# A change to a kernel

A Trainium2 kernel in Tile. Each change is traced through the code before it is run; then its result is given, and at the end why.

## The inputs

From the reference program:

~~~python
D_MODEL = 1024
BATCH = 1
SEQ = 256
DEPTH = 1
SSM_WIDTH = D_MODEL
SSM_GROUP = 16
SSM_GROUPS = SSM_WIDTH // SSM_GROUP
SSM_STATE = 64
SSM_CHUNK = 128
DT_MIN = 1e-3
DT_MAX = 1e-1
HEAD_DIM = 64
HEADS_PER_GROUP = D_MODEL // 128
DILATED_GROUPS = ((128, 1), (512, 4), (2048, 16))
N_DIL = len(DILATED_GROUPS)
ATTN_WIDTH = HEADS_PER_GROUP * HEAD_DIM
QKV_WIDTH = N_DIL * ATTN_WIDTH
ROPE_DIM = HEAD_DIM // 4
ROPE_THETA = 500000.0
Q_BLOCK = 128
NEG_INF = -1e30
EPS = 1e-6
SPLITS = (SSM_WIDTH, SSM_WIDTH, QKV_WIDTH, QKV_WIDTH, QKV_WIDTH, ATTN_WIDTH, D_MODEL, D_MODEL)
IN_WIDTH = sum(SPLITS)
HG_HEADS = 4
HG_DK = 128
HG_DV = 128
HG_WIDTH = HG_HEADS * HG_DK
HG_CHUNK = 64
DA_HEADS = 4
DA_HEAD = 64
DA_VDIM = 2 * DA_HEAD
DA_QK_WIDTH = DA_HEADS * 2 * DA_HEAD
DA_WIDTH = DA_HEADS * DA_VDIM
ROPE_THETA_2 = 10000.0
N_GROUPS = 4
EXPERTS_PER_GROUP = 8
N_EXPERTS = N_GROUPS * EXPERTS_PER_GROUP
TOP_K = 2
D_FF_EXPERT = 512
MOE_BLOCK = 128
def setup_inputs(seed=0):
    out = dict(first_inputs(seed))
    for name, value in second_inputs(seed + 1).items():
        if name != "x":
            out[name + "_2"] = value
    return out
def setup_inputs(seed=0):
    import zlib
    import numpy as np
    out = dict(_drawn_inputs(seed))
    spreads = {}
    factors = {'norm_w': 3.113,
     'lam_re': 200.0,
     'lam_im': 2.731,
     'b_re': 2.885,
     'b_im': 4.164,
     'c_im': 2.961,
     'q_norm_w': 3.795,
     'k_norm_w': 4.434,
     'hg_out_norm_2': 28.88,
     'da_k_norm_2': 15.481,
     'da_out_norm_2': 107.351,
     'b_router_group_2': 29.112,
     'b_router_expert_2': 31.856,
     'norm_mix_2': 2.956,
     'da_q_norm_2': 4.734,
     'norm_moe_2': 7.776}
    for name, (base, spread) in spreads.items():
        noise = np.random.default_rng([zlib.crc32(name.encode()), seed]).standard_normal(out[name].shape)
        drawn = base * np.exp(spread * noise) if base else spread * noise
        out[name] = __import__('jax').numpy.asarray(drawn.astype(out[name].dtype))
    for name, factor in factors.items():
        out[name] = (out[name] * factor).astype(out[name].dtype)
    return out
~~~

## The kernel

This version passes the check below. Parts that the changes do not touch are left out, as marked.

~~~python
import math
from collections import deque
import numpy as np
import concourse.bass as bass
import concourse.tile as tile
from concourse import mybir
F32 = mybir.dt.float32
F32R = mybir.dt.float32r
I32 = mybir.dt.int32
AF = mybir.ActivationFunctionType
ALU = mybir.AluOpType
AX = mybir.AxisListType.X
PSUM = bass.MemoryType.PSUM
T = 256
DM = 1024
# ... lines 16 to 35 left out
C_KEEP = _columns(C_OFF, [("ident", 128), ("iota", 256), ("rev", 8), ("tok", 2)])
# ... lines 37 to 75 left out
class Heap:
# ... lines 77 to 85 left out
    def alloc(self, *shape, must=True, top=False, low=False):
        size = int(np.prod(shape))
        nu = -(-size // self.UNIT)
        if self.minor is not None and nu <= 4:
            b = self.minor.alloc(*shape, must=False)
            if b is not None:
                return b
        step = 8 if nu >= 8 else self.step
        best = None
        aligned = (top or low) and nu >= 16
        starts = range((self.n - nu) % 16 if aligned else 0, self.n - nu + 1, 16 if aligned else step)
        for s in starts:
            if any(self.used[s:s + nu]):
                continue
            key = -s if top else s if low else (s + nu > self.soft, max(self.freed[s:s + nu]), s)
            if best is None or key < best[0]:
                best = (key, s)
        if best is None:
            if must:
                raise RuntimeError(f"heap full: {size} of {sum(not u for u in self.used) * self.UNIT} free")
            return None
        s = best[1]
        for i in range(s, s + nu):
            self.used[i] = True
        self.peak = max(self.peak, sum(self.used))
        return Buf(self, s, nu, shape, size)
# ... lines 112 to 115 left out
class Slots:
# ... lines 117 to 133 left out
    def alloc(self, *shape, must=True, top=False, low=False, dt=F32R):
        size = int(np.prod(shape))
        nu = -(-size // Heap.UNIT)
        best = None
        for i, (o, n) in enumerate(zip(self.first, self.sizes)):
            if self.dt[i] != dt and any(self.used[o:o + n]):
                continue
            for s in range(o, o + n - nu + 1, min(nu, 8)):
                if any(self.used[s:s + nu]):
                    continue
                key = (0 if low else self.dt[i] != dt, 0 if low else max(self.freed[s:s + nu]), s)
                if best is None or key < best[0]:
                    best = (key, i, s)
        if best is None:
            if must:
                raise RuntimeError(f"slots full: {size}")
            return None
        _, i, s = best
        self.make(i, dt)
        for u in range(s, s + nu):
            self.used[u] = True
        self.peak = max(self.peak, sum(self.used))
        return Buf(self, s, nu, shape, size)
# ... lines 157 to 176 left out
    def free(self):
        h = self.heap
        h.clock += 1
        for i in range(self.s, self.s + self.nu):
            assert h.used[i]
            h.used[i] = False
            h.freed[i] = h.clock
# ... lines 184 to 195 left out
class Kernel:
    def __init__(self, tc, I, out, dbg=None, cap=CAP, stop=None):
        self.tc, self.nc, self.I, self.out, self.dbg, self.cap, self.stop = tc, tc.nc, I, out, dbg, cap, stop
        nc = self.nc
        self.V, self.A, self.G, self.PE = nc.vector, nc.scalar, nc.gpsimd, nc.tensor
# ... lines 201 to 204 left out
        (eng or self.V).tensor_tensor(out=out, in0=a, in1=b, op=op)
    def mul(self, out, a, b, eng=None):
        self.tt(out, a, b, ALU.mult, eng)
    def add(self, out, a, b, eng=None):
        self.tt(out, a, b, ALU.add, eng)
    def sub(self, out, a, b, eng=None):
        self.tt(out, a, b, ALU.subtract, eng)
    def ts(self, out, a, s1, op0, s2=None, op1=None, eng=None):
        kw = dict(op1=op1) if op1 is not None else {}
        (eng or self.V).tensor_scalar(out=out, in0=a, scalar1=s1, scalar2=s2, op0=op0, **kw)
    def stt(self, out, a, s, b, op0, op1):
        self.V.scalar_tensor_tensor(out=out, in0=a, scalar=s, in1=b, op0=op0, op1=op1)
    def act(self, out, a, func, **kw):
        self.A.activation(out, a, func, **kw)
    def small(self, *shape, name="sm"):
        return self.ring.take(*shape)
    def psum(self, kind, *shape):
        n = int(np.prod(shape))
        t = self.pp.tile([128, n], F32, name=kind, tag=kind)
        return shaped(t, shape)
# ... lines 225 to 244 left out
    def exp_small(self, out, x):
        n = x.shape[1]
        xc = self.small(n, name="exc")
        self.ts(xc, x, 88.0, ALU.min, -87.0, ALU.max)
        k = self.small(n, name="exk")
        self.ts(k, xc, 1.4426950408889634, ALU.mult, MAGIC, ALU.add)
        self.ts(k, k, -MAGIC, ALU.add)
        r = self.small(n, name="exr")
        self.stt(r, k, -LN2_1, xc, ALU.mult, ALU.add)
        self.stt(r, k, -LN2_2, r, ALU.mult, ALU.add)
        p = self.small(n, name="exp")
        self.ts(p, r, 1.0 / 40320, ALU.mult)
        for c in (5040.0, 720.0, 120.0, 24.0, 6.0, 2.0, 1.0):
            self.stt(p, p, 1.0 / c, r, ALU.add, ALU.mult)
        e = self.small(n, name="exe")
        self.ts(e.bitcast(I32), k, 127.0, ALU.add, 8388608.0, ALU.mult)
        self.stt(out, p, 1.0, e, ALU.add, ALU.mult)
    def sincos(self, cos, sin, x):
        n = x.shape[1]
        k = self.small(n, name="sck")
        self.ts(k, x, INV2PI, ALU.mult, MAGIC, ALU.add)
        self.ts(k, k, -MAGIC, ALU.add)
        r = self.small(n, name="scr")
        self.stt(r, k, -TWO_PI_1, x, ALU.mult, ALU.add)
        self.stt(r, k, -TWO_PI_2, r, ALU.mult, ALU.add)
        self.stt(r, k, -TWO_PI_3, r, ALU.mult, ALU.add)
        self.ts(r, r, PI_IN, ALU.min, -PI_IN, ALU.max)
        self.act(sin, r, AF.Sin)
        a = self.small(n, name="sca")
        self.stt(a, r, -1.0, r, ALU.mult, ALU.min)
# ... lines 275 to 277 left out
    def cmul(self, ore, oim, ar, ai, br, bi, t, eng=None, imneg=False):
# ... lines 279 to 281 left out
        self.sub(ore, t1, t2, eng)
        self.mul(t1, ar, bi, eng)
        self.mul(t2, ai, br, eng)
        self.add(oim, t1, t2, eng)
    def stream(self, order):
# ... lines 287 to 307 stand in the diff
        self.lo_n = getattr(self, "lo_n", 0) + 1
        return self.G if (self.lo_n * self.pool_num) % self.pool_den < self.pool_num else self.V
    def next_weights(self, key):
        while not self.ready:
            if not self.loaded:
                self.pull_load()
            self.pull_split()
        k2, hi, lo = self.ready.popleft()
        assert k2 == key, (k2, key)
        return hi, lo
    def advance(self):
        for _ in range(2):
            while len(self.loaded) < self.depth_load and self.wq:
                self.pull_load()
            while len(self.ready) < self.depth_split and self.loaded:
                self.pull_split()
    def prefetch(self):
        self.pf_due += self.pf_rate
        if not self.wq and self.WR not in self.mheaps:
            self.mheaps.append(self.WR)
        while self.pf_due >= 1:
            if len(self.mw) >= self.pf_limit:
                self.pf_due = 1.0
# ... lines 331 to 351 stand in the diff
            if h == 0 and k == 8:
                self.side_run()
        self.prefetch()
        evac(ps)
        self.side_run()
    def run_mid(self, n):
        while self.mid and n:
            self.mid.pop(0)()
            n -= 1
    def side_add(self, gen, rate):
        self.side.append([gen, rate, 0.0])
    def side_run(self, part=0.5):
        for s in list(self.side):
            s[2] += s[1] * part
            while s[2] > 0:
# ... lines 367 to 371 left out
                if n is None:
                    break
                s[2] -= n
    def side_drain(self, gen):
        for s in list(self.side):
            if s[0] is gen:
                for _ in gen:
                    pass
                self.side.remove(s)
    def raw_T(self, x, c, wcol, hi, lo):
        ps = self.psum("s", 2, 2, 128)
        for j in range(2):
            kk = 2 * c + j
            for tb in range(2):
                self.PE.transpose(ps[:, j, tb], x[:, tb, kk * 128:(kk + 1) * 128], self.ident)
        for j in range(2):
            kk = 2 * c + j
            w, p = wcol[:, kk:kk + 1], ps[:, j].rearrange("p a b -> p (a b)")
            self.act(hi[:, kk], p, AF.Copy, scale=w)
            self.stt(lo[:, kk], p, w, hi[:, kk].bitcast(F32), ALU.mult, ALU.subtract)
    def token_scale(self, ss, name):
        ms = self.small(2, name="ms")
# ... lines 394 to 399 stand in the diff
        ps = self.psum("s", 256)
        self.PE.matmul(ps, self.con("ones"), d.ap.rearrange("p a b -> p (a b)"), start=True, stop=True)
        d.free()
        self.rows = self.FS.alloc(256)
        self.act(self.rows.ap, ps, AF.Copy)
    def scaled(self, out, ps):
        self.mul(out, ps, bc(self.rows.ap, 1, 2))
    def scaled_tok(self, out, ps):
        for tb in range(2):
            self.act(out[:, tb], ps[:, tb], AF.Copy, scale=self.rstd[:, tb:tb + 1])
    def silu2(self, out, ps):
        t = self.E.alloc(2, 256)
        self.scaled(out, ps)
        self.act(t.ap, out, AF.Tanh, scale=0.5)
        self.stt(out, t.ap, 1.0, out, ALU.add, ALU.mult)
        t.free()
    def tanh_half(self, out, ps):
        self.scaled(out, ps)
        self.act(out, out, AF.Tanh, scale=0.5)
    def split(self, hi, lo, x):
        self.act(hi, x, AF.Copy)
        self.sub(lo, x, hi.bitcast(F32))
    def ssm_tables(self):
        p, s = self.par, self.small
# ... lines 424 to 504 left out
        F = self.F
# ... lines 506 to 514 left out
    def ssm(self, u2, uT):
        tb, V, G, PE = self.tabs, self.V, self.G, self.PE
        F = self.F
        for B in range(4):
# ... lines 519 to 523 left out
            w1, o1, o2 = (shaped(x.ap.rearrange("p a b -> p (a b)"), (8, 8, 8)) for x in (tp, tc_, ts_))
# ... lines 525 to 634 left out
            for bl in range(2):
# ... lines 636 to 643 left out
                for d in range(4):
                    PE.matmul(py[:, d * 64:], self.bd[:, bl, d], uT[:, blk, :256 - 64 * d], start=False, stop=d == 3,
                              skip_group_check=True)
                yy = F.alloc(256)
                self.stt(yy.ap, uT[:, blk], self.par("d_skip")[:, blk:blk + 1], py, ALU.mult, ALU.add)
                sq = F.alloc(256)
# ... lines 650 to 675 left out
    def head_prep(self, which, raw, sqs):
        F, V, PE = self.F, self.V, self.PE
# ... lines 678 to 684 left out
        for tb in range(2):
# ... lines 686 to 713 left out
    def attention(self, qT, kT, v, zz, a):
        F, V, PE = self.F, self.V, self.PE
# ... lines 716 to 766 left out
    def run(self):
        tc = self.tc
        with tc.tile_pool(name="keep", bufs=1) as self.keepp:
# ... lines 770 to 777 left out
            self.WR = Slots(self.keepp, "WR", (4, 8, 8, 8, 8), (F32, F32) + (F32R,) * 3)
            self.O = Slots(self.keepp, "O", (1,), (F32R,))
# ... lines 780 to 795 left out
            def tile(shape, dt, name, tag):
                return pp.tile(shape, dt, name=name, tag=tag, bufs=bufs[tag])
        self.pp = P
    def con(self, name):
        o, n = C_OFF[name]
        return self.cst[:, o:o + n] if o < C_KEEP else self.cst2[:, o - C_KEEP:o - C_KEEP + n]
    def par(self, name):
        o, n = P_OFF[name]
        return self.prm[:, o:o + n] if o < P_KEEP else self.prm2[:, o - P_KEEP:o - P_KEEP + n]
    def setup(self):
        nc, I = self.nc, self.I
        self.side, self.mid = [], []
# ... lines 808 to 812 left out
        self.ring = Ring(self.keepp.tile([128, RING_COLS], F32, name="ring"), RING_COLS)
        self.cst = self.keepp.tile([128, C_KEEP], F32, name="cst")
        self.prm = self.keepp.tile([128, P_KEEP], F32, name="prm")
        self.cst2, self.prm2 = self.K.alloc(NC_CONST - C_KEEP), self.K.alloc(NC_PAR - P_KEEP)
        self.K.sq = self.K.alloc(128)
        sq = Ring(self.K.sq.ap, 128)
        self.sq = {n: sq.take(w) for n, w in (("q", 48), ("k", 48), ("dq", 16), ("dk", 16))}
# ... lines 820 to 828 stand in the diff
    def first_block(self):
        nc, I, F, R = self.nc, self.I, self.F, self.R
        V, A, G, PE = self.V, self.A, self.G, self.PE
        win = I["w_in"]
        order = []
# ... lines 834 to 836 left out
        for key, c in seq1:
            order.append((key, win[c], 8))
        for key, n, k in (("ao", 4, 4), ("glu", 4, 8), ("so", 4, 8), ("wo", 4, 8)):
            order += [(key, I["w_" + key][c], k) for c in range(n)]
        for key, n, c0 in (("hf", 2, 2), ("hq", 2, 0), ("hi", 2, 4), ("hog", 2, 6), ("dq", 2, 8), ("dk", 2, 10),
                           ("dv", 2, 12), ("gh", 4, 14), ("gd", 4, 18)):
            order += [(key, I["w_in_2"][c0 + c], 8) for c in range(n)]
# ... lines 844 to 865 stand in the diff
                def g(ps):
                    self.scaled(dst[:, 2 * c:2 * c + 2], ps)
                return g
# ... lines 869 to 876 stand in the diff
                    pass
        u2 = F.alloc(16, 2, 64)
        us = self.u_dram.rearrange("(i q g p) (s c) -> q s p i g c", q=2, g=2, p=16, s=4)
        with nc.allow_non_contiguous_dma(reason="256-byte rows"):
            for q in range(2):
# ... lines 882 to 885 left out
        self.show("uT", uT.ap)
        self.g_hi, self.g_lo = R.alloc(8, 256), R.alloc(8, 256)
        ssm = self.ssm(u2, uT)
        self.side_add(ssm, SIDE[0])
        def heads(c, raw, sq):
            def g(ps):
                self.scaled_tok(raw[:, 2 * c:2 * c + 2].rearrange("p m t d -> p t m d"),
                                ps.rearrange("p t (m d) -> p t m d", m=2))
                t = self.E.alloc(2, 2, 128)
                self.act(t.ap, raw[:, 2 * c:2 * c + 2], AF.Square)
                V.tensor_reduce(out=shaped(sq, (12, 2, 2))[:, 2 * c:2 * c + 2], in_=t.ap.rearrange("p m t (h d) -> p m t h d", d=64),
# ... lines 897 to 902 left out
        for which in "kq":
            raw = F.alloc(12, 2, 128)
            sq = self.sq[which]
            for c in range(6):
                self.dense(which, hT[0], hT[1], heads(c, raw, sq), token_major=True)
            preps.append(self.head_prep(which, raw.ap, sq))
            self.side_add(preps[-1], SIDE[1])
            trans[which] = raw
        v = F.alloc(2, 24, 64)
        self.amask = F.alloc(1024)
        nc.sync.dma_start(self.amask.ap, I["amask"])
        for c in range(6):
            def ev(ps, c=c):
                self.scaled_tok(v[:, :, c * 4:c * 4 + 4], shaped_ps(ps))
            self.dense("v", hT[0], hT[1], ev, token_major=True)
# ... lines 918 to 958 left out
        for c in range(4):
            def ev(ps, c=c):
                w = slice(2 * c, 2 * c + 2)
                self.stt(ra[:, w], ra[:, w], 1.0, ps, ALU.add, ALU.mult)
# ... lines 963 to 968 left out
        for c in range(4):
            def ev(ps, c=c):
                w = slice(2 * c, 2 * c + 2)
                t, y = self.E.alloc(2, 256), self.E.alloc(2, 256)
                self.act(t.ap, ps, AF.Tanh, scale=0.25)
                self.add(y.ap, self.g_hi[:, w].bitcast(F32), self.g_lo[:, w].bitcast(F32))
                self.stt(t.ap, t.ap, 1.0, y.ap, ALU.add, ALU.mult)
                self.mul(t.ap, t.ap, zs[:, w])
                self.split(s_hi[:, w], s_lo[:, w], t.ap)
                t.free()
                y.free()
# ... lines 980 to 984 left out
        for c in range(4):
            def ev(ps, c=c):
                w = slice(2 * c, 2 * c + 2)
                self.stt(rs[:, w], rs[:, w], 1.0, ps, ALU.add, ALU.mult)
                t = self.E.alloc(2, 256)
                nat = t.ap.rearrange("p b (c s) -> p b s c", s=4)
                for b in range(2):
                    self.stt(nat[:, b], ra[:, 2 * c + b].rearrange("p (s c) -> p s c", s=4), 4.0,
                             rs[:, 2 * c + b].rearrange("p (s c) -> p s c", s=4), ALU.mult, ALU.add)
                self.split(m_hi[:, w], m_lo[:, w], t.ap)
                t.free()
# ... lines 996 to 1000 left out
        for c in range(4):
            def ev(ps, c=c):
                self.residual(xn, ss8, c, 0.0625)(ps)
                self.mid.append(lambda: self.raw_T(xn, c, self.par("norm_mix"), *self.hT2))
# ... lines 1005 to 1018 left out
    def hgrn(self, hq, kf, v, hog, o_hi, o_lo):
        F, V, PE, G = self.F, self.V, self.PE, self.G
# ... lines 1021 to 1028 left out
        V.tensor_tensor_scan(out=bf, data0=rf, data1=bf, initial=0.0, op0=ALU.mult, op1=ALU.add)
# ... lines 1030 to 1036 left out
        self.act(kr.ap, qr.ap, AF.Exp, scale=-1.0)
# ... lines 1038 to 1045 left out
        self.act(ke.ap, ke.ap, AF.Exp, scale=-1.0)
# ... lines 1047 to 1053 left out
        ps = self.psum("s", 4, 2, 64)
# ... lines 1055 to 1100 left out
    def head_norm(self, o, w, mult, o_hi, o_lo):
        F = self.F
        sq = F.alloc(4, 256)
        pns = []
        for hh in range(0, 4, 2):
            sl = slice(hh, hh + 2)
# ... lines 1107 to 1112 left out
        self.act(sq.ap, sq.ap, AF.Exp, scale=-0.5)
        yield 1.0
        for hh in range(0, 4, 2):
            sl = slice(hh, hh + 2)
# ... lines 1117 to 1131 left out
        self.V.tensor_reduce(out=s, in_=t, axis=AX, op=ALU.add)
# ... lines 1133 to 1151 left out
    def da_prep(self, raw, sqs, tab):
        F, PE = self.F, self.PE
# ... lines 1154 to 1159 left out
        for tb in range(2):
# ... lines 1161 to 1180 left out
    def da(self, q, k, v, o_hi, o_lo):
        F, V, PE = self.F, self.V, self.PE
# ... lines 1183 to 1186 left out
        def scores(u):
# ... lines 1188 to 1192 left out
            for m in range(2):
# ... lines 1194 to 1198 left out
                self.act(s[:, m, :n], s[:, m, :n], AF.Exp, scale=-1.0, bias=zm[:, 0, m:m + 1],
                         accum_out=zm[:, 1, m:m + 1])
# ... lines 1201 to 1215 left out
        def values(u):
            h, qb = u
            if h not in po:
                po[h] = self.psum("o", 2, 128)
# ... lines 1220 to 1222 left out
            if qb:
                self.act(o[:, h], po.pop(h).rearrange("p a b -> p (a b)"), AF.Copy)
# ... lines 1225 to 1236 left out
    def second_block(self):
        nc, I, F, R = self.nc, self.I, self.F, self.R
        V, A, G, PE = self.V, self.A, self.G, self.PE
        self.pool_num, self.pool_den = 1, 2
        self.F.soft = self.F.n - 16 * PF[0]
        self.pf_limit, self.pf_rate = PF[0], PFR[0]
        self.da_setup()
        lb = shaped(self.par("hg_lb"), (2, 4))
        e = self.small(2, 4, name="lbe")
        mx = self.small(4, name="lbm")
        self.tt(mx, lb[:, 0], lb[:, 1], ALU.max)
        for i in range(2):
            self.sub(e[:, i], lb[:, i], mx)
        e2 = self.small(8, name="lbe2")
        self.exp_small(e2, e.rearrange("p a b -> p (a b)"))
        half = self.keepp.tile([128, 4], F32, name="half")
        nhalf = self.keepp.tile([128, 4], F32, name="nhalf")
        self.add(half, e2[:, 0:4], e2[:, 4:8])
        V.reciprocal(half, half)
        self.mul(half, half, e2[:, 0:4])
        self.ts(half, half, -0.5, ALU.mult, 0.5, ALU.add)
        self.ts(nhalf, half, -1.0, ALU.mult)
        hT = self.hT2
        def scale():
# ... lines 1261 to 1266 stand in the diff
            def ev(ps, c=c):
                t = self.E.alloc(2, 256)
                self.tanh_half(t.ap, ps)
                for j in range(2):
                    h = 2 * c + j
                    self.ts(kf[:, h], t[:, j], nhalf[:, h:h + 1], ALU.mult, half[:, h:h + 1], ALU.add)
                t.free()
            self.dense("hf", hT[0], hT[1], ev)
        hq = F.alloc(4, 256)
        for c in range(2):
            def ev(ps, c=c):
                self.scaled(hq[:, 2 * c:2 * c + 2], ps)
            self.dense("hq", hT[0], hT[1], ev)
        hv = F.alloc(2, 512)
        for c in range(2):
            def ev(ps, c=c):
                self.scaled_tok(hv[:, :, c * 256:c * 256 + 256], ps)
            self.dense("hi", hT[0], hT[1], ev, token_major=True)
        hog = F.alloc(4, 256)
        hg_hi, hg_lo = R.alloc(4, 256), R.alloc(4, 256)
        hg = self.hgrn(hq, kf, hv, hog, hg_hi, hg_lo)
        for c in range(2):
            def ev(ps, c=c):
                self.silu2(hog[:, 2 * c:2 * c + 2], ps)
            self.dense("hog", hT[0], hT[1], ev)
        self.side_add(hg, SIDE[3])
        qk, preps = {}, []
        for key in ("dq", "dk"):
            raw = F.alloc(4, 2, 128)
            sq = self.sq[key]
            for c in range(2):
                def ev(ps, c=c):
                    self.scaled_tok(raw[:, 2 * c:2 * c + 2].rearrange("p h t d -> p t h d"),
                                    ps.rearrange("p t (h d) -> p t h d", h=2))
                    t = self.E.alloc(2, 2, 128)
                    self.act(t.ap, raw[:, 2 * c:2 * c + 2], AF.Square)
                    V.tensor_reduce(out=shaped(sq, (4, 2, 2))[:, 2 * c:2 * c + 2],
                                    in_=t.ap.rearrange("p h t (m d) -> p h t m d", d=64), axis=AX, op=ALU.add)
                    t.free()
                self.dense(key, hT[0], hT[1], ev, token_major=True)
            preps.append(self.da_prep(raw, sq, "da_qn" if key == "dq" else "da_kn"))
# ... lines 1308 to 1310 left out
        for c in range(2):
            def ev(ps, c=c):
                self.scaled_tok(dv[:, :, c * 256:c * 256 + 256], ps)
# ... lines 1314 to 1321 left out
        for key in ("gh", "gd"):
            gates[key] = F.alloc(8, 256)
            for c in range(4):
                def ev(ps, c=c, g=gates[key]):
                    self.tanh_half(g[:, 2 * c:2 * c + 2], ps)
# ... lines 1327 to 1332 left out
        for c in range(4):
            def ev(ps, c=c):
                w = slice(2 * c, 2 * c + 2)
                g = gates["gh"]
                self.stt(g[:, w], g[:, w], 1.0, ps, ALU.add, ALU.mult)
# ... lines 1338 to 1343 left out
        for c in range(4):
            def ev(ps, c=c):
                w = slice(2 * c, 2 * c + 2)
                t = self.E.alloc(2, 256)
                self.stt(t.ap, gates["gd"][:, w], 1.0, ps, ALU.add, ALU.mult)
                self.stt(t.ap, t.ap, 2.0, gates["gh"][:, w], ALU.mult, ALU.add)
                self.split(m_hi[:, w], m_lo[:, w], t.ap)
                t.free()
# ... lines 1352 to 1354 left out
        x2 = self.x1
# ... lines 1356 to 1368 left out
        def routed(c, tbs):
            n = len(tbs)
            xT = self.E.alloc(2, n, 128)
            def turn():
# ... lines 1373 to 1377 left out
                for j in range(2):
                    kk = 2 * c + j
                    self.act(xT[:, j], pt[:, j], AF.Copy, scale=self.par("norm_moe")[:, kk:kk + 1])
            def logits():
                for j in range(2):
                    kk = 2 * c + j
                    for i, tb in enumerate(tbs):
                        PE.matmul(pl[:, tb], xT[:, j, i], wr[:, kk], start=kk == 0 and tb == 0, stop=kk == 7,
                                  skip_group_check=True)
                xT.free()
            return turn, logits
        for c in range(3):
            def ev(ps, c=c):
                self.residual(x2, ss8, c, 0.25)(ps)
                self.mid += routed(c, (0, 1))
            self.dense("wo2", m_hi, m_lo, ev, token_major=True)
        part = self.small(2)
        V.tensor_reduce(out=part, in_=shaped(ss8, (2, 4))[:, :, 0:3], axis=AX, op=ALU.add)
# ... lines 1396 to 1404 left out
        for tb in range(2):
            ps = self.psum("d", 2, 256)[:, 0]
            one = slice(tb, tb + 1)
# ... lines 1408 to 1416 left out
            sq, ms = self.small(1), self.small(1)
# ... lines 1418 to 1436 left out
        for _ in range(WARM[1]):
            PE.matmul(self.psum("s", 384), self.ident, self.cst[:, :384], start=True, stop=True)
        wr.free()
        self.x2 = x2
        self.show("x2", x2.ap)
    def moe_stream(self):
        I = self.I
# ... lines 1444 to 1451 left out
        for c in range(4):
            for g in range(2):
                src = I["w2"][2 * p + g][:, :, :, c * 256:c * 256 + 256]
# ... lines 1455 to 1457 left out
        for _ in range(2):
            self.first.append(self.mq[2])
            del self.mq[2]
    def moe_load(self, n=1000, mq=None, heaps=None):
        mq = self.mq if mq is None else mq
        while mq and n:
            key, src, shape = mq[0]
# ... lines 1465 to 1479 left out
    def route(self, lg):
        V, PE = self.V, self.PE
# ... lines 1482 to 1537 left out
        G = self.G
        eg, zs, gw = s(2, 4), s(2, 2), s(2)
        self.sub(eg, gl, bc(gm, 2, 4), G)
        self.act(eg, eg, AF.Exp)
        self.add(zs, eg[:, :, 0:2], eg[:, :, 2:4], G)
        self.add(gw, zs[:, :, 0], zs[:, :, 1], G)
        V.reciprocal(gw, gw)
        d, w1, w2 = s(2, 4), s(2, 4), s(2, 4)
        self.sub(d, m2, m1, G)
        self.act(d, d, AF.Exp)
        self.ts(w1, d, 1.0, ALU.add, eng=G)
        V.reciprocal(w1, w1)
        self.mul(w1, w1, gh, G)
        self.mul(gw, gw, self.rstd2, G)
        self.mul(gw, gw, self.rstd2, G)
        self.ts(gw, gw, 0.5, ALU.mult, eng=G)
        self.mul(w1, w1, bc(gw, 2, 4), G)
        self.mul(w2, w1, d, G)
        tw = shaped(k.tile([128, 68], F32, name="tw"), (2, 34))
        G.tensor_copy(tw[:, :, 0], self.con("tok"))
        self.ts(tw[:, :, 1], self.rstd2, 0.5, ALU.mult, eng=G)
        self.mul(h1, h1, bc(w1, 3, 8), G)
        self.mul(h2, h2, bc(w2, 3, 8), G)
        self.add(tw[:, :, 2:34].rearrange("p t (g e) -> p t g e", g=4), h1, h2, G)
# ... lines 1562 to 1567 left out
    def expert_pair(self, xg, w, info, add, pre=None, mid=None, parts=2):
        F, PE = self.F, self.PE
        hs = []
        for name in ("w1", "w3"):
            ph = self.psum("h", 512)
            for kk in range(8):
                if pre and name == "w1" and kk % 4 == 0:
                    pre(kk)
                for g in range(2):
                    PE.matmul(ph[g * 64:g * 64 + 64], xg[:, kk, g * 64:g * 64 + 64],
                              w(name, kk // 4, g)[:, kk % 4], start=kk == 0, stop=kk == 7)
# ... lines 1579 to 1585 stand in the diff
        self.mul(t.ap, t.ap, hs[1])
        pt = self.psum("r", 4, 128)
        for kk in range(4):
            PE.transpose(pt[:, kk], t[:, kk * 128:kk * 128 + 128], self.ident)
# ... lines 1590 to 1597 stand in the diff
            if parts == 2:
                order = [(c, 2 * h + i) for h in range(2) for c in range(2) for i in range(2)]
            else:
                order = [(c, kk) for c in range(2) for kk in range(4)]
            for c, kk in order:
                for g in range(2):
                    if parts == 2:
                        rhs = w("w2", kk // 2, g)[:, kk % 2, c * n:c * n + n]
                    else:
                        rhs = w("w2", first + c, g)[:, kk // 2, kk % 2]
                    PE.matmul(pys[c][g * 64:g * 64 + 64], hT[:, kk, g * 64:g * 64 + 64], rhs, start=kk == 0, stop=kk == 3)
                if parts == 2 and c and kk % 2:
                    w("w2", kk // 2, None)
            for c in range(2):
                y = [self.Y.alloc(n, low=True) for _ in range(2)]
                self.act(y[0].ap, pys[c], AF.Copy, scale=ws)
                self.stt(y[1].ap, pys[c], ws, y[0].ap.bitcast(F32), ALU.mult, ALU.subtract)
                add(slice((first + c) * n, (first + c) * n + n), oht, y)
# ... lines 1616 to 1622 stand in the diff
            ps = self.psum(tag, n, 128)
            for j in range(n):
                sl = slice((h + j) * 128, (h + j + 1) * 128)
                for tb in range(2):
                    self.PE.matmul(ps[:, j], x[:, tb, sl], oh[:, tb], start=tb == 0, stop=tb == 1)
            for j in range(n):
                w = self.par("norm_moe")[:, h + j:h + j + 1]
                if (h // n) % 2:
                    self.ts(dst[:, h + j], ps[:, j], w, ALU.mult)
                else:
                    self.act(dst[:, h + j], ps[:, j], AF.Copy, scale=w)
    def slots(self, ps, w_a, w_b, oht):
        tr, ws = self.small(2), self.small(1)
# ... lines 1636 to 1638 left out
        self.ts(oht, self.con("iota"), tr[:, 0:1], ALU.is_equal)
        return tr[:, 1:2], ws, oht
    def moe(self, pp):
        nc, I, F, R = self.nc, self.I, self.F, self.R
        V, A, G, PE = self.V, self.A, self.G, self.PE
        bufs = {"h": 2, "r": 2, "acc": 4}
        class P:
            @staticmethod
            def tile(shape, dt, name, tag):
                return pp.tile(shape, dt, name=name, tag=tag, bufs=bufs[tag])
        self.pp = P
        x2 = self.x2
        y0 = self.WR.alloc(4, 256, low=True)
        self.Y = Heap(y0.ap.rearrange("p a b -> p (a b)"))
        self.F.minor = None
# ... lines 1654 to 1666 left out
        xg = self.F0.alloc(8, 128)
        tw = None
        def scatter(p):
            def add(cols, oht, y):
                a = slice(cols.start % 512, (cols.stop - 1) % 512 + 1)
                for tb in range(2):
                    for i in range(2):
                        PE.matmul(acc[tb][cols.start // 512][:, a], oht[:, tb * 128:tb * 128 + 128], y[i].ap,
                                  start=p == 0 and i == 0, stop=p == npair - 1 and i == 1, skip_group_check=True)
                if p == npair - 1:
                    nonlocal o
                    o = o or F.alloc(2, DM)
                    for tb in range(2):
                        self.add(o[:, tb, cols], x2[:, tb, cols], acc[tb][cols.start // 512][:, a])
                    nc.sync.dma_start(od[:, :, cols], o[:, :, cols])
            return add
        def pick(p):
            oh = self.S.alloc(2, 2, 64)
            for tb in range(2):
                self.tt(oh[:, tb], iview, bc(r1[:, tb, 2 * p:2 * p + 2], 2, 64), ALU.is_equal)
            if cap < 64:
                V.memset(oh[:, :, :, cap:], 0.0)
            oh2 = oh.ap.rearrange("p t g n -> p t (g n)")
# ... lines 1690 to 1703 stand in the diff
                if tw is None:
                    tw = next(route)
                    self.show("tw", tw)
                    next(route)
                oh, oh2 = picked
                ps = self.psum("r", 34)
                for tb in range(2):
                    PE.matmul(ps, oh2[:, tb], tw[:, tb], start=tb == 0, stop=tb == 1)
# ... lines 1712 to 1722 stand in the diff
                        self.mw.pop((p, name, h, g_)).free()
                    self.moe_load()
                    return None
                return self.mw[p, name, h, g]
            self.expert_pair(xg, w, info, scatter(p), None if p else pre, mid, 2 if p < npair - 1 else 4)
            oht.free()
        for x in list(self.mw.values()):
            x.free()
        return o, x2, tw, r1
    def moe_rest(self, o, x2, tw, r1):
        nc, tc, I, F, R = self.nc, self.tc, self.I, self.F, self.R
        V, PE = self.V, self.PE
        npair, cap = NE // 2, self.cap
        od = self.out.rearrange("(b p) d -> p b d", p=128)
        rounds = -(-(T - cap) // 64)
        tab = nc.dram_tensor("slot_scratch", [npair, 128, 2, 6], F32, kind="Internal").ap()
        most = nc.values_load(self.most[0:1, 0:1], min_val=0, max_val=T)
        with tc.If(most > cap):
# ... lines 1741 to 1748 left out
            bigs = [F.alloc(2, 2, 2048) for _ in range(2)]
            xg = F.alloc(8, 128)
            sl = F.alloc(2, 6)
            oh, oht = F.alloc(2, 128), self.O.alloc(256)
            for r in range(rounds):
                with tc.For_i(0, npair, 1) as p:
                    nc.sync.dma_start(sl.ap.rearrange("p t n -> p (t n)"),
                                      tab[bass.ds(p, 1)].rearrange("q p t n -> p (q t n)"))
                    lim = self.small(2, 2)
                    self.ts(lim, sl[:, :, 4:6], -float(cap + 64 * r), ALU.add)
# ... lines 1759 to 1761 left out
                    self.gather(x2, oh, xg)
                    ps = self.psum("r", 4)
                    for tb in range(2):
                        PE.matmul(ps, oh[:, tb], sl[:, tb, 0:4], start=tb == 0, stop=tb == 1)
                    info = self.slots(ps, 2, 3, oht.ap)
                    seen = {}
                    def w(name, h, g):
                        if g is None:
                            return None
                        if name not in seen:
                            big = bigs[name == "w3"]
                            src = I[name][bass.ds(p * 2, 2)]
                            for h_ in range(2):
                                nc.sync.dma_start(big[:, :, h_], src[:, h_].rearrange("e p a n -> p e (a n)"))
# ... lines 1776 to 1778 left out
                    def add(cols, oht_, y):
                        for tb in range(2):
                            pa = self.psum("acc", 512)
                            for i in range(2):
                                PE.matmul(pa, oht_[:, tb * 128:tb * 128 + 128], y[i].ap, start=i == 0, stop=i == 1)
                            self.add(o[:, tb, cols], o[:, tb, cols], pa)
# ... lines 1785 to 1796 stand in the diff
    def chunks(w):
        k, n = w.shape
        return np.ascontiguousarray(w.reshape(k // 128, 128, n // 256, 256).transpose(2, 1, 0, 3))
    def cols(v):
        return np.asarray(v).reshape(-1, 128).T
    def rep(v):
        v = np.asarray(v).reshape(1, -1)
        return np.broadcast_to(v, (128, v.shape[1]))
# ... lines 1805 to 1811 stand in the diff
        A[name] = chunks(f[key][0])
    for name, key in (("w1", "w1_2"), ("w3", "w3_2"), ("w2", "w2_2")):
        w = f[key][0]
        e, k, n = w.shape
        A[name] = np.ascontiguousarray(w.reshape(e, 2, k // 256, 128, n).transpose(0, 1, 3, 2, 4))
    A["cst"], A["amask"] = constants()
# ... lines 1818 to 1821 left out
    put("norm_w", cols(f["norm_w"][0]))
    put("norm_mix", cols(f["norm_mix_2"][0]))
    put("d_skip", cols(f["d_skip"][0]))
    put("qn_cm", np.concatenate([f["q_norm_w"][0].T] * 2, 0))
    put("kn_cm", np.concatenate([f["k_norm_w"][0].T] * 2, 0))
    put("hg_lb", f["hg_lb_2"].reshape(2, 4, 128).transpose(2, 0, 1).reshape(128, 8))
# ... lines 1828 to 1836 left out
    def pairs(v):
        v = np.asarray(v)
        return v.reshape((32, 128) + v.shape[2:]).swapaxes(0, 1)
# ... lines 1840 to 1842 left out
    A["prm"] = prm
    sprm = [pairs(v).reshape(128, 4, 1, 8, 16) for v in (f["b_re"][0], f["b_im"][0], f["c_re"][0].transpose(0, 2, 1),
                                                         f["c_im"][0].transpose(0, 2, 1))]
    A["sprm"] = np.ascontiguousarray(np.concatenate(sprm, 2).swapaxes(0, 1))
    rt = np.concatenate([f["w_router_group_2"][0], f["w_router_expert_2"][0]], 1)
    A["router"] = np.ascontiguousarray(rt.reshape(8, 128, 36).transpose(1, 0, 2))
    return A
def kernel(**inputs):
    import concourse.bacc as bacc
    from concourse.bass_utils import run_bass_kernel_spmd
    A = lay(inputs)
    nc = bacc.Bacc("TRN2", target_bir_lowering=False, num_devices=1)
    I = {k: nc.dram_tensor(f"in_{k}_dram", a.shape, mybir.dt.from_np(a.dtype), kind="ExternalInput").ap()
# ... lines 1856 to 1861 left out
~~~

## The check

Each version is built for the chip and then run in the instruction-level simulator with its race detector on. The run must end, and the outputs must be finite and agree with the reference within bounds. A version can fail by a data race, a semaphore race, a deadlock, NaN or inf, wrong values, a read of memory that it has not written, or a refusal by the build. The simulator fills memory that was never written with NaN and refuses most reads of bytes that still belong to an earlier tile. Tile gives a tile its slot at its first write; tiles of one tag take their slots in the order in which the code first writes them, while other ready work may be reordered; a deadlock over slots is found when the kernel is built.

## Change 1, to the kernel above

~~~diff
--- before.py
+++ after.py
@@ -287,21 +287,32 @@
         self.wq = deque((key, src[:, h:h + 4]) for key, src, k in order for h in range(0, k, 4))
         self.loaded = deque()
         self.ready = deque()
-    def pull_load(self):
+    def pull_load(self, between=None):
         if not self.wq:
             return
         key, src = self.wq.popleft()
         w = self.WR.alloc(4, 256, dt=F32)
-        self.nc.sync.dma_start(w.ap, src)
+        if between is None:
+            self.nc.sync.dma_start(w.ap, src)
+        else:
+            for i in range(0, 4, 2):
+                between(i)
+                self.nc.sync.dma_start(w[:, i:i + 2], src[:, i:i + 2])
         self.loaded.append((key, w))
-    def pull_split(self):
+    def pull_split(self, before=None):
         if not self.loaded:
             return
         key, w = self.loaded.popleft()
         hi = self.WR.alloc(4, 256)
         lo = self.WR.alloc(4, 256)
-        self.act(hi.ap, w.ap, AF.Copy)
-        self.sub(lo.ap, w.ap, hi.ap.bitcast(F32), self.lo_engine())
+        if before is None:
+            self.act(hi.ap, w.ap, AF.Copy)
+            self.sub(lo.ap, w.ap, hi.ap.bitcast(F32), self.lo_engine())
+        else:
+            for i in range(0, 4, 2):
+                before(i)
+                self.act(hi[:, i:i + 2], w[:, i:i + 2], AF.Copy)
+                self.sub(lo[:, i:i + 2], w[:, i:i + 2], hi[:, i:i + 2].bitcast(F32))
         w.free()
         self.ready.append((key, hi, lo))
     def lo_engine(self):
@@ -331,21 +342,24 @@
                 return
             self.pf_due -= 1
             self.moe_load(1)
-    def dense(self, key, x_hi, x_lo, evac, token_major=False, k=8):
+    def dense(self, key, x_hi, x_lo, evac, token_major=False, k=8, rows_first=False):
         ps = self.psum("d", 2, 256)
         for h in range(0, k, 4):
             hi, lo = self.next_weights(key)
-            for j in range(2):
+            order = [(j, kk) for j in range(2) for kk in range(4)]
+            if rows_first:
+                order = [(j, kk) for kk in range(4) for j in range(2)]
+            for i, (j, kk) in enumerate(order):
                 sl = slice(j * 128, (j + 1) * 128)
-                for kk in range(4):
-                    for n, (w, x) in enumerate(((hi, x_hi), (hi, x_lo), (lo, x_hi))):
-                        if token_major:
-                            lhsT, rhs = x[:, h + kk, sl], w[:, kk, :]
-                        else:
-                            lhsT, rhs = w[:, kk, sl], x[:, h + kk, :]
-                        self.PE.matmul(ps[:, j], lhsT, rhs, start=h == 0 and j == 0 and kk == 0 and n == 0,
-                                       stop=h == k - 4 and kk == 3 and n == 2, skip_group_check=True)
-                self.run_mid(1)
+                for n, (w, x) in enumerate(((hi, x_hi), (hi, x_lo), (lo, x_hi))):
+                    if token_major:
+                        lhsT, rhs = x[:, h + kk, sl], w[:, kk, :]
+                    else:
+                        lhsT, rhs = w[:, kk, sl], x[:, h + kk, :]
+                    self.PE.matmul(ps[:, j], lhsT, rhs, start=h == 0 and i == 0 and n == 0,
+                                   stop=h == k - 4 and kk == 3 and n == 2, skip_group_check=True)
+                if i % 4 == 3:
+                    self.run_mid(1)
             hi.free()
             lo.free()
             self.advance()
@@ -394,6 +408,7 @@
         self.ts(ms, ss, 1.0 / DM, ALU.mult, EPS, ALU.add)
         self.rstd = self.keepp.tile([128, 2], F32, name="rstd" + name)
         self.rsqrt(self.rstd, ms)
+    def token_rows(self):
         d = self.E.alloc(2, 128)
         for tb in range(2):
             self.ts(d[:, tb], self.ident, self.rstd[:, tb:tb + 1], ALU.mult)
@@ -820,9 +835,6 @@
         self.epsb = self.keepp.tile([128, 1], F32, name="epsb")
         self.V.memset(self.epsb, EPS)
         self.act(self.small(1), self.epsb, AF.Tanh)
-        self.x0 = self.F.alloc(2, DM)
-        nc.sync.dma_start(self.x0[:, :, :512], I["x_prm"][:, :, :512])
-        nc.sync.dma_start(self.cst[:, :128], I["cst"][:, :128])
         nc.sync.dma_start(self.prm, I["prm"][:, :P_KEEP])
         self.ident = self.con("ident")
         self.u_dram = nc.dram_tensor("u_scratch", [DM, T], F32, kind="Internal").ap()
@@ -844,22 +856,48 @@
         for key, n, k in (("bh", 4, 4), ("bd", 4, 4), ("wo2", 4, 8)):
             order += [(key, I["w_" + key][c], k) for c in range(n)]
         self.stream(order)
+        xT, sq = F.alloc(8, 256), F.alloc(8, 256)
+        hT = R.alloc(8, 256), R.alloc(8, 256)
+        zero = F.alloc(512)
+        V.memset(zero.ap, 0.0)
+        for _ in range(START):
+            PE.matmul(self.psum("s", 512), zero[:, :128], zero.ap, start=True, stop=True)
+        zero.free()
+        def fetch(h):
+            return lambda i: nc.sync.dma_start(xT[:, 4 * h + i:4 * h + i + 2], I["x_T"][:, 4 * h + i:4 * h + i + 2])
+        def raw(h):
+            def f(i):
+                for kk in range(4 * h + i, 4 * h + i + 2):
+                    w = self.par("norm_w")[:, kk:kk + 1]
+                    self.act(hT[0][:, kk], xT[:, kk], AF.Copy, scale=w)
+                    self.stt(hT[1][:, kk], xT[:, kk], w, hT[0][:, kk].bitcast(F32), ALU.mult, ALU.subtract)
+                c = slice(4 * h + i, 4 * h + i + 2)
+                self.mul(sq[:, c], xT[:, c], xT[:, c], G)
+            return f
+        for h in range(2):
+            self.pull_load(fetch(h))
+        nc.sync.dma_start(self.cst[:, :128], I["cst"][:, :128])
         self.pull_load()
-        nc.sync.dma_start(self.x0[:, :, 512:], I["x_prm"][:, :, 512:])
+        self.pull_split(raw(0))
         self.pull_load()
         nc.sync.dma_start(self.prm2.ap, I["prm"][:, P_KEEP:])
         nc.sync.dma_start(self.cst2.ap, I["cst"][:, C_KEEP:])
         nc.sync.dma_start(self.cst[:, 128:], I["cst"][:, 128:C_KEEP])
-        hT = R.alloc(8, 256), R.alloc(8, 256)
-        for c in range(4):
-            self.raw_T(self.x0, c, self.par("norm_w"), hT[0], hT[1])
-        ss = self.small(2, name="ss")
-        for tb in range(2):
-            self.act(self.x0[:, tb], self.x0[:, tb], AF.Square, accum_out=ss[:, tb:tb + 1])
-        self.token_scale(ss, "0")
-        self.x0.free()
+        self.pull_split(raw(1))
+        for w in (4, 2):
+            self.add(sq[:, 0:w], sq[:, 0:w], sq[:, w:2 * w], G)
+        one = self.keepp.tile([128, 1], F32, name="one")
+        V.memset(one, 1.0)
+        ss = self.psum("o", 2)
+        def norm():
+            for tb in range(2):
+                for kk in range(2):
+                    PE.matmul(ss[:, tb:tb + 1], sq[:, kk, tb * 128:tb * 128 + 128], one, start=tb == 0 and kk == 0, stop=kk == 1,
+                              skip_group_check=True)
+            self.token_scale(ss, "0")
+        xT.free()
+        sq.free()
         self.show("hT", hT[0].ap.bitcast(F32))
-        self.advance()
         uT = F.alloc(8, 256)
         def evac_to(dst):
             def f(c):
@@ -869,8 +907,15 @@
             return f
         ud = self.u_dram.rearrange("(b p) t -> p b t", p=128)
         for c in range(4):
-            self.dense("u", hT[0], hT[1], evac_to(uT)(c))
-            nc.sync.dma_start(ud[:, 2 * c:2 * c + 2], uT[:, 2 * c:2 * c + 2])
+            ev = evac_to(uT)(c)
+            def evac(ps, c=c, ev=ev):
+                ev(ps)
+                nc.sync.dma_start(ud[:, 2 * c:2 * c + 2], uT[:, 2 * c:2 * c + 2])
+            if c:
+                self.dense("u", hT[0], hT[1], evac)
+            else:
+                self.dense("u", hT[0], hT[1], lambda ps, evac=evac: self.mid.extend(
+                    [norm, lambda: None, self.token_rows, lambda: evac(ps)]), rows_first=True)
             if c == 1:
                 self.rope_tables()
                 for _ in self.ssm_tables():
@@ -1261,6 +1306,7 @@
             ss = self.small(2, name="ss")
             V.tensor_reduce(out=ss, in_=shaped(self.ss8, (2, 4)), axis=AX, op=ALU.add)
             self.token_scale(ss, "1")
+            self.token_rows()
         self.mid.append(scale)
         kf = F.alloc(4, 256)
         for c in range(2):
@@ -1579,7 +1625,11 @@
                 if kk % 4 == 3:
                     w(name, kk // 4, None)
             hs.append(ph)
+            if mid and name == "w1":
+                mid(0)
         rs, ws, oht = info()
+        if mid:
+            mid(1)
         t = self.S.alloc(512)
         self.act(t.ap, hs[0], AF.Tanh, scale=rs)
         self.stt(t.ap, t.ap, 1.0, hs[0], ALU.add, ALU.mult)
@@ -1590,8 +1640,6 @@
         t.free()
         hT = self.S.alloc(4, 128)
         self.act(hT.ap, pt, AF.Copy)
-        if mid:
-            mid(0)
         n = DM // parts
         for first in range(0, parts, 2):
             pys = [self.psum("r", n) for _ in range(2)]
@@ -1616,7 +1664,7 @@
                 for x in y:
                     x.free()
         if mid:
-            mid(1)
+            mid(2)
         hT.free()
     def gather(self, x, oh, dst, tag="r", n=4, start=0, stop=8):
         for h in range(start, stop, n):
@@ -1690,14 +1738,14 @@
             return oh, oh2
         def pre(kk):
             nonlocal acc
-            self.gather(x2, picked[1], xg, "acc", 2, kk, kk + 4)
+            self.gather(x2, coming[1], xg, "acc", 2, kk, kk + 4)
             if kk:
                 acc = [[self.psum("acc", 512) for _ in range(2)] for _ in range(2)]
         acc = None
-        picked = pick(0)
+        coming = pick(0)
         for p in range(npair):
             self.moe_load()
-            oht = None
+            oht, picked = None, coming
             def info():
                 nonlocal tw, oht
                 oht = self.O.alloc(256)
@@ -1712,11 +1760,12 @@
                 oh.free()
                 return self.slots(ps, 2 + 2 * p, 3 + 2 * p, oht.ap)
             def mid(i):
-                nonlocal picked
+                nonlocal coming
                 if p + 1 < npair:
                     if i == 0:
-                        picked = pick(p + 1)
-                    self.gather(x2, picked[1], xg, start=4 * i, stop=4 * i + 4)
+                        coming = pick(p + 1)
+                    else:
+                        self.gather(x2, coming[1], xg, start=4 * i - 4, stop=4 * i)
             def w(name, h, g):
                 if g is None:
                     for g_ in range(2):
@@ -1785,12 +1834,13 @@
                     self.expert_pair(xg, w, lambda: info, add)
             for tb in range(2):
                 nc.sync.dma_start(od[:, tb], o[:, tb])
+START = 3
 WARM = (2, 7)
 SIDE = (5.6, 2.5, 3.0, 3.5, 3.0, 3.0)
 PF = (5, 6, 9, 20)
 PFR = (0.4, 0.5, 0.6, 1.0)
 HEAPS = (("F", 108), ("E", 6), ("FS", 12), ("K", 8))
-RING_COLS = 440
+RING_COLS = 432
 def lay(inputs):
     f = {k: np.asarray(v) for k, v in inputs.items()}
     A = {}
@@ -1805,7 +1855,7 @@
     x = f["x"][0]
     A["x"] = np.ascontiguousarray(x)
     xp = x.reshape(64, 4, DM).transpose(1, 0, 2).reshape(2, 128, DM)
-    A["x_prm"] = np.ascontiguousarray(xp.transpose(1, 0, 2))
+    A["x_T"] = np.ascontiguousarray(xp.reshape(T, 8, 128).transpose(2, 1, 0))
     A["pos"] = np.ascontiguousarray(f["positions"][0].reshape(64, 4).T.reshape(2, 128).T)
     for name, key in (("w_in", "w_in"), ("w_glu", "w_glu"), ("w_ao", "w_attn_out"), ("w_so", "w_ssm_out"), ("w_wo", "w_o"),
                       ("w_in_2", "w_in_2"), ("w_bh", "w_branch_hg_2"), ("w_bd", "w_branch_da_2"), ("w_wo2", "w_out_2")):
~~~

### Trace

1. Hunks in order.
 - `pull_load` and `pull_split` get hooks and a two-row form (WR slots).
 - `dense` gets `rows_first` and one flattened loop (PSUM tag `d`).
 - `token_scale` is cut in two; the tail becomes `token_rows` (E, FS, tag `s`).
 - `setup` loses `x0` and the load of `cst[:, :128]`.
 - `first_block` loads `x_T` into `xT`, warms PE from `zero`, builds `hT` and `sq` directly, and defers `norm` (tag `o`) and the first evacuation to `self.mid`.
 - `scale` in the second block adds `token_rows`.
 - `expert_pair` calls `mid` at three places; `pick` moves earlier (S heap, tag `r`, `xg`).
 - Constants: `START = 3`, `RING_COLS` 440 to 432, and `x_T` replaces `x_prm`.

2. Host layout. `xp` is (2,128,1024) in permuted token order. `xp.reshape(T, 8, 128).transpose(2, 1, 0)` gives [128 dims, 8 blocks, 256 tokens], element (d, kk, tb*128+p) = xp[tb, p, kk*128+d]. The old path transposed `x[:, tb, kk*128:...]` into `ps[:, j, tb]`, which is the same order. No printed line still names `x_prm`.

3. Hooked loads. For h=0 the trips are i=0 and i=2: `xT[:, 0:2]`, `w[:, 0:2]`, `xT[:, 2:4]`, `w[:, 2:4]`. For h=1 the rows are 4:6 and 6:8. All eight rows of `xT` and all four of each `w` are written. Four loads and two splits follow: three F32 pieces are held after the third load (3 x 1024 columns against sizes 4+8 of 256 columns), then the first split frees one before the fourth load. Two hi/lo pairs take 16 of the 24 F32R units. It fits.

4. Hooked splits. `raw(0)` at i=0 writes `hT` rows 0 and 1 and `sq[:, 0:2]`, and i=2 does rows 2 and 3; `raw(1)` covers 4 to 7. Each reads rows loaded by DMAs emitted earlier. The GpSimd multiply has SBUF operands only, so the PSUM ban does not apply. Does `self.par("norm_w")` exist by then? The `prm` DMA is in `setup`; `prm2` is loaded only after `raw(0)` is emitted. If `norm_w` lay past `P_KEEP`, this would be a read of unwritten bytes. The offset table is left out. The early load of `prm` ahead of `prm2` and the first use of `norm_w` point to the kept part, but this stays a small open risk.

5. Constants moved. `ident` is in `cst[:, :128]`, now loaded after the first two weight pieces. Its first printed readers are `token_rows`, emitted much later. The warm-up uses `zero`, written by `V.memset` first, and its PSUM tile of 512 floats is one bank.

6. `dense` flags. With `rows_first` the order is (0,0),(1,0),(0,1)...; start is set only at h=0, i=0, n=0, so the bank's bits clear once. Block j=1 then meets clear bits and overwrites, as the Trainium skill's PSUM page states for disjoint columns after a single `first_mm`. In the default order i=0 is j=0, kk=0, and i=3 and i=7 give the same two `run_mid` calls per half.

7. Deferred work. Dense c=0 ends with `self.mid.extend([norm, lambda: None, self.token_rows, lambda: evac(ps)])`. Dense c=1 has two halves of two `run_mid(1)` calls, so: h=0 i=3 norm, h=0 i=7 nothing, h=4 i=3 `token_rows`, h=4 i=7 evac of c=0. Then its own evac runs. `self.rows` exists before both `scaled` calls, and the queue is empty before `rope_tables`. Two `d` tiles live at once; the count for `d` is left out, although plain double buffering needs two. The c=2 tile waits for an evacuation already emitted ahead of it. The lambdas bind `evac` and `c` by default arguments, and `ps` is per call.

8. `sq.free()` comes before `norm` is emitted. Who could take those bytes? `uT = F.alloc(8, 256)` follows; the heap key prefers units with the lowest `freed`, so fresh space wins. Even if it overlapped, the first writer of `uT` is `evac` of c=0, emitted after `norm`, and Tile orders write after read. No side generator exists yet. One `prefetch` occurs in between; at the printed rates up to 0.6 it could not reach one load, while the initial rate is unseen. This closes well enough.

9. Sum of squares. w=4 adds rows 4:8 into 0:4; w=2 adds 2:4 into 0:2. `norm` sums kk=0,1 with `sq` block as [128,128] stationary and `one` as [128,1] moving, giving tokens on partitions. Start is only at tb=0, kk=0; column 1 finds a clear bit and overwrites. Both operands are F32. VectorE then reads `ss` from PSUM as its only tensor input, which is legal. Tag `o` exists, as `po[h] = self.psum("o", 2, 128)` uses it; whether the same pool serves both blocks is in left-out lines.

10. Second block. `scale` calls `token_scale` and then `token_rows`, the old sequence.

11. MoE closures. At p=0, `coming = pick(0)`, `picked = coming`; `pre` gathers with `coming` at kk=0 and 4, before `mid(0)` replaces it. `info` reads `picked`, still pair p, and frees that `oh`. `mid(1)` gathers rows 0:4 and `mid(2)` rows 4:8 for p+1. Does `mid(1)` overwrite `xg` too early? Both w1 and w3 loops are emitted before it, so the writes follow the reads. At the last p the guard skips. In `moe_rest`, `mid` is None.

12. Tag `r`, two buffers: order is info, gather, `pt`, two `pys`, gather. Each single tile's readers are emitted before the tile two later; the `pys` pair needs exactly two, and both are evacuated in turn before `mid(2)`. No cycle.

13. S heap. Two `oh` buffers (256 floats each) now overlap until `info`, then `t` of 512. Of these buffers the old peak was `hT` 512 plus `oh` 256; their total does not grow, but a small heap could fragment so that `t` lacks contiguous units. S's size is left out.

14. Ring. 8 columns are 32 bytes, which pay for the tile `one`. The wrap comes sooner, and a small value held long could be overwritten. The first block's `ss` no longer takes ring columns, but the longest lifetime cannot be formed from the printed lines.

15. Weighing. No fault was followed to a failure. Remaining doubts are the S heap's size (a build refusal), the shortened ring (wrong values) and `norm_w`'s place. The riskiest new access is `norm` reading `sq` after its release, closed by the emission of `evac` after `norm` in `self.mid`. The forecast is a pass.

Verdict before the run: it passes the check (chance of passing: 80 in 100).

### Result

The version passed the check.

## Why change 1 passed

A near version produced NaN or inf:

~~~text
NonfiniteError: u_scratch has 4096 nan elements, 25%
~~~

From that version to this one:

~~~diff
--- before.py
+++ after.py
@@ -915,5 +915,5 @@
                 self.dense("u", hT[0], hT[1], evac)
             else:
-                self.dense("u", hT[0], hT[1], lambda ps: self.mid.extend(
+                self.dense("u", hT[0], hT[1], lambda ps, evac=evac: self.mid.extend(
                     [norm, lambda: None, self.token_rows, lambda: evac(ps)]), rows_first=True)
             if c == 1:
~~~

The weakest place is the deferred first evacuation. At c=0 `dense` only queues four callables on `self.mid`; `lambda: evac(ps)` runs at the fourth `run_mid(1)` of the c=1 `dense`, after `def evac` has been executed again for c=1. `lambda ps, evac=evac:` freezes the c=0 function when the outer lambda is made, and the inner lambda closes over that frozen name; `ps` is the outer call's own argument. This is Python's binding rule, read from the code.

The near version lacks only `evac=evac`. There the queued call finds the c=1 function, scales the c=0 bank into `uT[:, 2:4]` and stores that, and c=1 then overwrites both. Nothing writes `uT[:, 0:2]` or rows 0 to 255 of `u_scratch`.

The message fits: in the view `(i q g p) (s c)` each step of `i` spans 64 rows, so 256 rows are 4 of 16 values, or 25%. For one q, s and g the view holds 16 x 16 x 64 = 16384 elements and misses 4096. That the failing DMA read is cut per g is likely, since those lines are left out.

`norm` and `token_rows` leave the queue first, so `self.rows` exists before either `scaled`.

On a chip. No chip run of this version is shown, and a pass in the simulator leaves that open.

The trace in hindsight. The forecast was right. Step 7 decided it: it ran the four `run_mid(1)` calls by hand and closed the late binding with "by default arguments", the very binding the near version lacks. It did not follow what would be lost without it: rows 0 to 255 of `u_scratch`. Step 8 counts the printed rates only "up to 0.6": `PFR` also prints 1.0, at which a single `prefetch` reaches one load. The pass settles, in the simulator, the doubts about where `norm_w` lies (step 4), the count for `d` (step 7), tag `o` (step 9), S's size (step 13) and the ring of 432 columns (step 14). Those five steps rested on left-out lines, as did the unseen initial prefetch rate in step 8.

To carry over. When a change queues a loop's callback to run in a later iteration, check which function and arguments each closure holds at the moment it runs, and that every slice it should write is still written.
